# A change to a kernel

A Trainium2 kernel in Tile. Each change is traced through the code before it is run; then its result is given, and at the end why.

## The inputs

From the reference program:

~~~python
D_MODEL = 1024
BATCH = 1
SEQ = 1024
DEPTH = 1
GRID_W = 64
CTX_LEN = 256
N_FOURIER_GROUPS = 4
FOURIER_GROUP_W = 128
FOURIER_W = N_FOURIER_GROUPS * FOURIER_GROUP_W
N_HEADS = 8
QK_NOPE = 64
QK_ROPE = 32
HEAD_QK = QK_NOPE + QK_ROPE
V_DIM = 64
Q_LORA = 256
KV_LORA = 128
MLA_W = N_HEADS * V_DIM
N_BRANCH = 2
D_FF = 4 * D_MODEL
D_IN = FOURIER_W + Q_LORA + KV_LORA + QK_ROPE + N_BRANCH * D_MODEL
ROPE_THETA = 10000.0
Q_BLOCK = 128
EPS = 1e-6
kernel_name = "hybrid_fourier_mla_dit_block"
_drawn_inputs = setup_inputs
def setup_inputs(seed: int = 0) -> dict:
    key = jax.random.key(seed)
    ks = jax.random.split(key, 24)
    D, L = D_MODEL, DEPTH
    def w(k, shape, fan_in, mult=1.0):
        return jax.random.normal(k, shape, jnp.float32) * (mult * fan_in ** -0.5)
    def gain(k, shape):
        return 1.0 + 0.05 * jax.random.normal(k, shape, jnp.float32)
    return {
        "x": jax.random.normal(ks[0], (BATCH, SEQ, D), jnp.float32),
        "c": jax.random.normal(ks[1], (BATCH, D), jnp.float32),
        "ctx": jax.random.normal(ks[2], (BATCH, CTX_LEN, D), jnp.float32),
        "c_ctx": jax.random.normal(ks[3], (D,), jnp.float32),
        "ada_w": w(ks[4], (L, D, 6 * D), D, 0.5),
        "ada_b": 0.02 * jax.random.normal(ks[5], (L, 6 * D), jnp.float32),
        "norm1_g": gain(ks[6], (L, D)),
        "norm2_g": gain(ks[7], (L, D)),
        "w_in": w(ks[8], (L, D, D_IN), D),
        "b_gate": 0.02 * jax.random.normal(ks[9], (L, N_BRANCH * D), jnp.float32),
        "w_fourier": w(ks[10], (L, FOURIER_W, D), FOURIER_W),
        "q_norm_g": gain(ks[11], (L, Q_LORA)),
        "w_qb": w(ks[12], (L, Q_LORA, N_HEADS * HEAD_QK), Q_LORA),
        "kv_norm_g": gain(ks[13], (L, KV_LORA)),
        "w_kvb": w(ks[14], (L, KV_LORA, N_HEADS * (QK_NOPE + V_DIM)), KV_LORA),
        "q_gain": gain(ks[15], (L, HEAD_QK)),
        "k_gain": gain(ks[16], (L, HEAD_QK)),
        "w_mla_o": w(ks[17], (L, MLA_W, D), MLA_W),
        "w_out": w(ks[18], (L, D, D), D),
        "w_up": w(ks[19], (L, D, D_FF), D),
        "w_down": w(ks[20], (L, D_FF, D), D_FF),
    }
def setup_inputs(seed=0):
    import zlib
    import numpy as np
    out = dict(_drawn_inputs(seed))
    spreads = {}
    factors = {'ctx': 8.0,
     'c_ctx': 6.662,
     'norm1_g': 7.972,
     'b_gate': 23.109,
     'q_norm_g': 8.0,
     'w_qb': 3.945,
     'kv_norm_g': 8.0,
     'q_gain': 8.0,
     'k_gain': 8.0,
     'norm2_g': 4.965}
    for name, (base, spread) in spreads.items():
        noise = np.random.default_rng([zlib.crc32(name.encode()), seed]).standard_normal(out[name].shape)
        drawn = base * np.exp(spread * noise) if base else spread * noise
        out[name] = __import__('jax').numpy.asarray(drawn.astype(out[name].dtype))
    for name, factor in factors.items():
        out[name] = (out[name] * factor).astype(out[name].dtype)
    return out
~~~

## The kernel

This version passes the check below. Parts that the changes do not touch are left out, as marked.

~~~python
import math
from contextlib import ExitStack, nullcontext
import concourse.bass as bass
import concourse.tile as tile
from concourse import mybir
from concourse._compat import with_exitstack
from concourse.masks import make_identity
F32 = mybir.dt.float32
F32R = mybir.dt.float32r
F16 = mybir.dt.float16
BF16 = mybir.dt.bfloat16
I32 = mybir.dt.int32
AF = mybir.ActivationFunctionType
ALU = mybir.AluOpType
AX = mybir.AxisListType
P = 128
T = 1024
HF = 512
NC_ = 256
KB = 8
NH = 8
EPS = 1e-6
ADAB, N1G, N2G, BG, QNG, KVNG, QG, KG, KN = 0, 48, 56, 64, 80, 82, 83, 84, 85
LN_PS = 14.0 * math.log(2.0)
@with_exitstack
def hybrid_layer_kernel(ctx, tc, xT, ctxT, cvec, cctx, adaw, smalls, w_in4, w_in, w_qb, w_kvk, w_kvv, w_fo, w_f64,
                        w_mo, w_out, w_up, w_dn, tab, cch, sch, cpos, spos, alt, out):
    nc = tc.nc
    cst = ctx.enter_context(tc.tile_pool(name="cst", bufs=1))
    heap = ctx.enter_context(tc.tile_pool(name="heap", bufs=1))
    ps = ctx.enter_context(tc.tile_pool(name="ps", bufs=1, space=bass.MemoryType.PSUM))
    dp = ctx.enter_context(tc.tile_pool(name="dp", bufs=1, space=bass.MemoryType.DRAM))
    cnt = [0]
    def nm(s):
        cnt[0] += 1
        return f"{s}{cnt[0]}"
    def U(shape=(P, HF), dt=F32):
        return heap.tile(list(shape), dt, name=nm("u"), tag="u", bufs=58)
    def Tm(shape=(P, HF), dt=F32):
        return heap.tile(list(shape), dt, name=nm("t"), tag="t", bufs=8)
    def AB(shape, dt=F32):
        return heap.tile(list(shape), dt, name=nm("ab"), tag="ab", bufs=5)
    PB = {"p0": 2, "p1": 2, "p2": 2, "p4": 2}
    CYC = ["p0", "p1", "p2", "p4"]
    cyc = [0]
    def PS(tag=None, shape=(P, HF)):
        if tag is None:
            tag = CYC[cyc[0] % 4]
            cyc[0] += 1
        return ps.tile(list(shape), F32, name=nm("ps"), tag=tag, bufs=PB[tag])
    def D(shape, dt=F32):
        return dp.tile(list(shape), dt, name=nm("d"))
    def f32(ap):
        return ap.bitcast(F32)
    def mm(o, l, r, start, stop):
        return nc.tensor.matmul(o, lhsT=l, rhs=r, start=start, stop=stop)
    def mm3(o, trip, start=True, stop=True):
        n = len(trip)
        m0 = None
        for i, (lh, ll, rh, rl) in enumerate(trip):
            m = mm(o, lh, rh, start and i == 0, False)
            m0 = m0 or m
            mm(o, lh, rl, False, False)
            mm(o, ll, rh, False, stop and i == n - 1)
        return m0.ins
    def tt(o, a, b, op, eng=None):
        (eng or nc.vector).tensor_tensor(out=o, in0=a, in1=b, op=op)
    def stt(o, a, s, b, op0, op1):
        nc.vector.scalar_tensor_tensor(out=o, in0=a, scalar=s, in1=b, op0=op0, op1=op1)
    def act(o, i, f, **k):
        nc.scalar.activation(out=o, in_=i, func=f, **k)
    def split(src, h, l, eng=None):
        act(h, src, AF.Copy)
        tt(l, src, f32(h), ALU.subtract, eng)
    def wsplit(src, rows=P, cols=T, eng=None):
        raw = heap.tile([rows, cols], F32, name=nm("wr"), tag="wr", bufs=2)
        nc.sync.dma_start(out=raw, in_=src)
        h = heap.tile([rows, cols], F32R, name=nm("wh"), tag="wh", bufs=3)
        l = heap.tile([rows, cols], F32R, name=nm("wl"), tag="wl", bufs=3)
        split(raw, h, l, eng)
        return h, l
    def rchain(pin, inv, rows, n, mk):
        v = mk((rows, n))
        nc.vector.tensor_scalar(out=v, in0=pin, scalar1=inv, scalar2=EPS, op0=ALU.mult, op1=ALU.add)
        y = mk((rows, n))
        act(y, v, AF.Abs_reciprocal_sqrt)
        s = mk((rows, n))
        act(s, y, AF.Square)
        stt(v, v, -0.5, s, ALU.mult, ALU.mult)
        stt(s, v, 1.5, y, ALU.add, ALU.mult)
        return s
    sm = cst.tile([P, 86], F32, name="sm")
    nc.sync.dma_start(out=sm, in_=smalls)
    ones = cst.tile([P, P], F32, name="ones")
    nc.vector.memset(ones, 1.0)
    onesr = cst.tile([P, P], F32R, name="onesr")
    act(onesr, ones, AF.Copy)
    ident = cst.tile([P, P], F32, name="ident")
    make_identity(nc, ident)
    adam = cst.tile([P, 48], F32, name="adam")
    adac = cst.tile([P, 16], F32, name="adac")
    ax = cst.tile([P, 8], F32, name="ax")
    ac = cst.tile([P, 8], F32, name="ac")
    ax2 = cst.tile([P, 8], F32, name="ax2")
    g1h = cst.tile([P, 8], F32, name="g1h")
    bg2 = cst.tile([P, 16], F32, name="bg2")
    nc.vector.tensor_scalar_mul(out=bg2, in0=sm[:, BG:BG + 16], scalar1=0.5)
    qgs = cst.tile([P, 1], F32, name="qgs")
    nc.vector.tensor_scalar_mul(out=qgs, in0=sm[:, QG:QG + 1], scalar1=96.0 ** -0.5)
    lnps = cst.tile([P, 1], F32, name="lnps")
    nc.vector.memset(lnps, LN_PS)
    selq = cst.tile([P, 15], F32, name="selq")
    nc.vector.memset(selq, 0.0)
    nc.vector.memset(selq[:, 7:8], 1.0)
    selk = cst.tile([P, 14], F32, name="selk")
# ... lines 116 to 118 left out
    def ada(sil, blk, col, mk="wr"):
        bias = sm[:, ADAB + blk:ADAB + blk + 1]
        if mk == "u":
            for i in range(2):
                raw = U()
                nc.sync.dma_start(out=raw, in_=adaw[blk][:, i * HF:(i + 1) * HF])
                junk = Tm((P, HF), BF16)
                nc.vector.tensor_tensor_reduce(out=junk, in0=raw, in1=sil[i], scale=1.0,
                                               scalar=col if i else bias, op0=ALU.mult, op1=ALU.add, accum_out=col)
            return
        raw = AB((P, T)) if mk == "ab" else heap.tile([P, T], F32, name=nm("wr"), tag="wr", bufs=2)
        nc.sync.dma_start(out=raw, in_=adaw[blk])
        junk = Tm((P, T), BF16)
        nc.vector.tensor_tensor_reduce(out=junk, in0=raw, in1=sil, scale=1.0, scalar=bias,
                                       op0=ALU.mult, op1=ALU.add, accum_out=col)
    def stats_mm(o, sqs):
        for i, s in enumerate(sqs):
            mm(o, ones, s, i == 0, i == len(sqs) - 1)
    def modul(xk, a, R, b, h, l, n=HF, pool=False):
        t = Tm((P, n))
        stt(t, xk, a, R, ALU.mult, ALU.mult)
        if pool:
            act(t, t, AF.Identity, bias=b)
            split(t, h, l, nc.gpsimd)
            return
        act(h, t, AF.Identity, bias=b)
        stt(l, t, b, f32(h), ALU.add, ALU.subtract)
    gate_d = [[D([P, HF]) for _ in range(2)] for _ in range(16)]
    wq_d = [[D([96, HF]) for _ in range(2)] for _ in range(NH)]
    CN = [HF, HF, NC_]
    CO = [0, HF, T]
    wk_d = [D([P, T + NC_]) for _ in range(4)]
    kro_d = D([32, T + NC_])
    rq_d = [D([8, HF]) for _ in range(2)]
    rk_d = D([8, T + NC_])
    p_d = [D([P, 514]) for _ in range(2)] + [D([4, 514])]
    q_d = [D([P, HF]) for _ in range(2)]
    events = []
    def at(t, fn):
        cnt[0] += 1
        events.append((t, cnt[0], fn))
    def advance(t):
        while True:
            e = min((e for e in events if e[0] <= t), default=None)
            if e is None:
                return
            events.remove(e)
            e[2]()
    MANUAL = {mybir.EngineType.PE, mybir.EngineType.SP, mybir.EngineType.DVE, mybir.EngineType.Activation,
              mybir.EngineType.Pool}
    rows = [U((1, HF)) for _ in range(4)]
    sil = heap.tile([P, T], F32, name="sil", tag="sil", bufs=1)
    silc = U(), U()
    xs = [[U() for _ in range(KB)] for _ in range(2)]
    hxh = [[None, None] for _ in range(KB)]
    hxl = [[None, None] for _ in range(KB)]
    wk8 = [None] * KB
    R01 = [None, None]
    acc4 = [[None] * 4 for _ in range(2)]
    def silu_rows():
        for i in range(4):
            nc.sync.dma_start(out=rows[i], in_=(cvec, cctx)[i // 2][:, i % 2 * HF:(i % 2 + 1) * HF])
    def silu_of(i):
        p = PS(("p0", "p1")[i // 2])
        mm(p, ones[0:1, :], rows[i], True, True)
        act(sil[:, i * HF:(i + 1) * HF] if i < 2 else silc[i - 2], p, AF.Silu)
    def stat_plan(half, ts):
        x = {}
        def sq(j):
            x[j] = [Tm(), Tm()]
            for i in range(2):
                act(x[j][i], xs[half][2 * j + i], AF.Square)
        def mms(j):
            if j == 0:
                x["p"] = PS("p2")
            mm(x["p"], ones, x[j][0], j == 0, j == 3)
        def c1():
            x["v"], x["y"], x["s"] = U(), U(), U()
            nc.vector.tensor_scalar(out=x["v"], in0=x["p"], scalar1=1.0 / T, scalar2=EPS, op0=ALU.mult, op1=ALU.add)
        def c2():
            act(x["y"], x["v"], AF.Abs_reciprocal_sqrt)
            act(x["s"], x["y"], AF.Square)
        def c3():
            stt(x["v"], x["v"], -0.5, x["s"], ALU.mult, ALU.mult)
            stt(x["s"], x["v"], 1.5, x["y"], ALU.add, ALU.mult)
            R01[half] = x["s"]
        for j in range(4):
            at(ts[j], lambda j=j: sq(j))
            at(ts[j] + 1.2, lambda j=j: tt(x[j][0], x[j][0], x[j][1], ALU.add))
            at(ts[j] + 1.9, lambda j=j: mms(j))
        at(ts[3] + 2.6, c1)
        at(ts[3] + 3.3, c2)
        at(ts[3] + 4.9, c3)
    def ada_plan(k, t):
        raw = {}
        def load(i):
            raw[i] = AB((P, T))
            nc.sync.dma_start(out=raw[i], in_=adaw[8 - 8 * i + k])
        def red(i):
            blk = 8 - 8 * i + k
            junk = Tm((P, T), BF16)
            nc.vector.tensor_tensor_reduce(out=junk, in0=raw[i], in1=sil, scale=1.0,
                                           scalar=sm[:, ADAB + blk:ADAB + blk + 1], op0=ALU.mult, op1=ALU.add,
                                           accum_out=adam[:, blk:blk + 1])
            if i == 0:
                stt(ax[:, k:k + 1], adam[:, 8 + k:9 + k], 1.0, sm[:, N1G + k:N1G + k + 1], ALU.add, ALU.mult)
        for i in range(2):
            at(t + 1.46 * i - DL, lambda i=i: load(i))
            at(t + 1.46 * (i + 1), lambda i=i: red(i))
    wpair = [None]
    def w_plan(k, t):
        x = {}
        def load():
            x["r"] = Tm()
            nc.sync.dma_start(out=x["r"], in_=w_in4[k])
        def high():
            if k < 6:
                if k % 2 == 0:
                    wpair[0] = (heap.tile([P, 2, HF], F32R, name=nm("wh"), tag="wh", bufs=3),
                                heap.tile([P, 2, HF], F32R, name=nm("wl"), tag="wl", bufs=3))
                wk8[k] = wpair[0][0][:, k % 2], wpair[0][1][:, k % 2]
            else:
                wk8[k] = U(dt=F32R), U(dt=F32R)
            act(wk8[k][0], x["r"], AF.Copy)
        at(t - DL, load)
        at(t + 0.8, high)
        at(t + 1.5, lambda: tt(wk8[k][1], x["r"], f32(wk8[k][0]), ALU.subtract, nc.gpsimd))
    def hx_plan(k, half, t, tm):
        x = {}
        def scale():
            x["t"] = Tm()
            stt(x["t"], xs[half][k], ax[:, k:k + 1], R01[half], ALU.mult, ALU.mult)
        def high():
            hxh[k][half], hxl[k][half] = U(dt=F32R), U(dt=F32R)
            act(x["t"], x["t"], AF.Identity, bias=adam[:, k:k + 1])
            act(hxh[k][half], x["t"], AF.Copy)
        def low():
            tt(hxl[k][half], x["t"], f32(hxh[k][half]), ALU.subtract, nc.gpsimd if half else nc.vector)
        def prod():
            wh, wl = wk8[k]
            for b, tag in enumerate(("p0", "p1", "p2", "p4")):
                if k == 0:
                    acc4[half][b] = PS(tag)
                mm3(acc4[half][b], [(wh[:, b * P:(b + 1) * P], wl[:, b * P:(b + 1) * P], hxh[k][half],
                                     hxl[k][half])], k == 0, k == KB - 1)
        at(t, scale)
        at(t + 0.7, high)
        at(t + 2, low)
        at(tm, prod)
    DL = 3.5
    at(-1, silu_rows)
    for i in range(4):
        at(2.6 + 0.9 * i, lambda i=i: silu_of(i))
    for half, base in ((0, 2.6), (1, 12.2)):
        for k in range(KB):
            at(base + 0.73 * k - DL, lambda half=half, k=k: nc.sync.dma_start(
                out=xs[half][k], in_=xT[k][:, half * HF:(half + 1) * HF]))
        stat_plan(half, [base + 1.46 * (j + 1) + 0.6 for j in range(4)])
    for k in range(KB):
        t = 8.5 if k == 0 else 18 + 3.64 * (k - 1)
        ada_plan(k, t)
        w_plan(k, t + 2.9)
        for half in range(2):
            ta = 14.6 if k == 0 and half == 0 else 21.7 + 5.1 * max(k - 1, 0) + 2.5 * half - (0.5 if k == 0 else 0)
            hx_plan(k, half, ta, ta + 3)
    with tc.manual_schedule(engines=MANUAL):
        advance(1000)
    def wlist(w):
        return [w[0][:, k * P:(k + 1) * P] for k in range(KB)], [w[1][:, k * P:(k + 1) * P] for k in range(KB)]
    def blk_mm(o, w, ah, al):
        wh, wl = w if isinstance(w[0], list) else wlist(w)
        mm3(o, [(wh[k], wl[k], ah[k], al[k]) for k in range(len(ah))])
    hx_h = [[hxh[k][hf] for k in range(KB)] for hf in range(2)]
    hx_l = [[hxl[k][hf] for k in range(KB)] for hf in range(2)]
    kvl_h, kvl_l = [None] * 3, [None] * 3
    ql_h = [[None] * 2, [None] * 2]
    ql_l = [[None] * 2, [None] * 2]
    krsq = [None] * 3
    def copy_out(pt, n, mk):
        raw = mk((P, n))
        act(raw, pt[:, :n], AF.Copy)
        return raw
    def kv_evac(raw, c):
        n = CN[c]
        sq = Tm((P, n))
        act(sq, raw, AF.Square)
        pst = PS("p0")
        mm(pst[:, :n], ones, sq, True, True)
        R = rchain(pst[:, :n], 1.0 / P, P, n, Tm)
        stt(raw, raw, sm[:, KVNG:KVNG + 1], R, ALU.mult, ALU.mult)
        kvl_h[c], kvl_l[c] = U((P, n), F32R), U((P, n), F32R)
        split(raw, kvl_h[c], kvl_l[c])
    def kr_evac(pt, c):
        n = CN[c]
        sq = U((P, n))
        act(sq[64:96], pt[64:96, :n], AF.Square)
        krsq[c] = sq
        o = Tm((P, n))
        if c < 2:
            t2 = Tm((P, n))
            tb = Tm()
            nc.sync.dma_start(out=tb, in_=tab[:, c * HF:(c + 1) * HF])
            stt(o[64:96], pt[64:96, :n], sm[64:96, KG:KG + 1], tb[64:96], ALU.mult, ALU.mult)
            stt(t2[64:96], pt[96:128, :n], sm[96:128, KG:KG + 1], tb[96:128], ALU.mult, ALU.mult)
            tt(o[64:96], o[64:96], t2[64:96], ALU.add)
        else:
            nc.vector.tensor_scalar_mul(out=o[64:96], in0=pt[64:96, :n], scalar1=sm[64:96, KG:KG + 1])
        nc.sync.dma_start(out=kro_d[:, CO[c]:CO[c] + n], in_=o[64:96])
    def ql_evac(pts, c):
        raws, sqs = pts, []
        for raw in raws:
            sq = Tm()
            act(sq, raw, AF.Square)
            sqs.append(sq)
        pst = PS("p0")
        stats_mm(pst, sqs)
        R = rchain(pst, 1.0 / 256, P, HF, Tm)
        for i in range(2):
            stt(raws[i], raws[i], sm[:, QNG + i:QNG + i + 1], R, ALU.mult, ALU.mult)
            ql_h[c][i], ql_l[c][i] = U(dt=F32R), U(dt=F32R)
            split(raws[i], ql_h[c][i], ql_l[c][i])
    kvr = [copy_out(acc4[c][0], HF, U) for c in range(2)]
    for c in range(2):
        kr_evac(acc4[c][1], c)
    qlr = [[copy_out(p, HF, U) for p in acc4[c][2:4]] for c in range(2)]
    for c in range(2):
        kv_evac(kvr[c], c)
        ql_evac(qlr[c], c)
    ccht = cst.tile([P, 65], F32, name="ccht")
    nc.sync.dma_start(out=ccht, in_=cch)
    scht = cst.tile([P, 64], F32, name="scht")
    nc.sync.dma_start(out=scht, in_=sch)
    Ah, Al = AB((P, 4, 260), F32R), AB((P, 4, 260), F32R)
    Bh, Bl = AB((P, 4, 256), F32R), AB((P, 4, 256), F32R)
    a5 = U((1, 2, 260), F32R)
    gcyc = [0]
    def gtag():
        gcyc[0] += 1
        return ("p0", "p1")[gcyc[0] % 2]
    def f_group(g):
        w = wsplit(w_in[4 + g])
        pts = []
        for hf in (1, 0):
            p = PS(gtag())
            blk_mm(p, w, hx_h[hf], hx_l[hf])
            pts.append(p)
            if hf == 1:
                f1 = Tm()
                act(f1, p, AF.Copy)
        p0 = pts[1]
        fe, fo = Tm(), Tm()
        act(fe[:, 0:1], p0[:, 0:1], AF.Copy)
        nc.gpsimd.memset(fo[:, 0:1], 0.0)
        tt(fe[:, 1:], p0[:, 1:], f1[:, 1:], ALU.add)
        tt(fo[:, 1:], p0[:, 1:], f1[:, 1:], ALU.subtract)
        pa, pb = PS("p2"), PS("p2")
        pav = pa[:, 0:260].rearrange("p (n c) -> p n c", c=65)
        pbv = pb[:, 0:256].rearrange("p (n c) -> p n c", c=64)
        p5 = PS("p1")
        mm(p5[0:1, 0:65], f1[:, 0:1], ccht, True, True)
        for n in range(4):
            mm(pav[:, n], fe[:, n * P:(n + 1) * P], ccht, True, True)
            mm(pbv[:, n], fo[:, n * P:(n + 1) * P], scht, True, True)
        for o, i in ((Ah[:, :, g * 64:(g + 1) * 64], pav[:, :, 0:64]), (Ah[:, :, 256 + g:257 + g], pav[:, :, 64:65]),
                     (Bh[:, :, g * 64:(g + 1) * 64], pbv),
                     (a5[:, 0, g * 64:(g + 1) * 64], p5[0:1, 0:64]), (a5[:, 0, 256 + g:257 + g], p5[0:1, 64:65])):
            act(o, i, AF.Copy)
        for o, i, h in ((Al[:, :, g * 64:(g + 1) * 64], pav[:, :, 0:64], Ah[:, :, g * 64:(g + 1) * 64]),
                        (Al[:, :, 256 + g:257 + g], pav[:, :, 64:65], Ah[:, :, 256 + g:257 + g]),
                        (Bl[:, :, g * 64:(g + 1) * 64], pbv, Bh[:, :, g * 64:(g + 1) * 64]),
                        (a5[:, 1, g * 64:(g + 1) * 64], p5[0:1, 0:64], a5[:, 0, g * 64:(g + 1) * 64]),
                        (a5[:, 1, 256 + g:257 + g], p5[0:1, 64:65], a5[:, 0, 256 + g:257 + g])):
            tt(o, i, f32(h), ALU.subtract)
    def gate(i, after=(None, None)):
        w = wsplit(w_in[8 + i])
        for hf in range(2):
            p = PS("p4")
            with (tc.issue_after(after[hf]) if after[hf] is not None else nullcontext()):
                blk_mm(p, w, hx_h[hf], hx_l[hf])
            g = heap.tile([P, HF], F32, name=nm("g"), tag="g", bufs=1)
            act(g, p, AF.Tanh, scale=0.5, bias=bg2[:, i:i + 1])
            nc.sync.dma_start(out=gate_d[i][hf], in_=g)
    def dft_c():
        th, tl = [], []
        for n in range(4):
            raw = Tm((P, 514))
            nc.sync.dma_start(out=raw, in_=cpos[n])
            h, l = U((P, 514), F32R), U((P, 514), F32R)
            split(raw, h, l)
            th.append(h)
            tl.append(l)
        raw = Tm((1, 514))
        nc.sync.dma_start(out=raw, in_=alt)
        ar = Tm((1, 514), F32R)
        act(ar, raw, AF.Copy)
        for m, (lo, hi) in enumerate(((0, 128), (128, 256), (256, 260))):
            M = hi - lo
            s = Tm((M, 514))
            for c0, c1 in ((0, 258), (258, 514)):
                p = PS("p2")
                o = p[0:M, 0:c1 - c0]
                mm3(o, [(Ah[:, n, lo:hi], Al[:, n, lo:hi], th[n][:, c0:c1], tl[n][:, c0:c1]) for n in range(4)],
                    True, False)
                mm(o, a5[:, 0, lo:hi], ar[:, c0:c1], False, False)
                mm(o, a5[:, 1, lo:hi], ar[:, c0:c1], False, True)
                act(s[:, c0:c1], o, AF.Copy)
            nc.sync.dma_start(out=p_d[m], in_=s)
    def dft_s():
        th, tl = [], []
        for n in range(4):
            raw = Tm()
            nc.sync.dma_start(out=raw, in_=spos[n])
            h, l = U((P, HF), F32R), U((P, HF), F32R)
            split(raw, h, l)
            th.append(h)
            tl.append(l)
        for m in range(2):
            p = PS("p2")
            mm3(p, [(Bh[:, n, m * P:(m + 1) * P], Bl[:, n, m * P:(m + 1) * P], th[n], tl[n]) for n in range(4)])
            s = Tm()
            act(s, p, AF.Copy)
            nc.sync.dma_start(out=q_d[m], in_=s)
    def context():
        for k in range(KB):
            ada(silc, 8 + k, adac[:, 8 + k:9 + k], "u")
            stt(ac[:, k:k + 1], adac[:, 8 + k:9 + k], 1.0, sm[:, N1G + k:N1G + k + 1], ALU.add, ALU.mult)
            ada(silc, k, adac[:, k:k + 1], "u")
            yield
        cr = []
        pst = PS("p0")
        for j in range(4):
            c = U((P, 2, NC_))
            for i in range(2):
                nc.sync.dma_start(out=c[:, i], in_=ctxT[2 * j + i])
            cr.append(c)
            sq = Tm((P, 2, NC_))
            act(sq, c, AF.Square)
            for i in range(2):
                mm(pst[:, :NC_], ones, sq[:, i], j == 0 and i == 0, j == 3 and i == 1)
        R = rchain(pst[:, :NC_], 1.0 / T, P, NC_, Tm)
        yield
        hch, hcl = [], []
        for j in range(4):
            h, l = U((P, 2, NC_), F32R), U((P, 2, NC_), F32R)
            for i in range(2):
                k = 2 * j + i
                modul(cr[j][:, i], ac[:, k:k + 1], R, adac[:, k:k + 1], h[:, i], l[:, i], NC_)
                hch.append(h[:, i])
                hcl.append(l[:, i])
        for b, ev in ((0, kv_evac), (1, kr_evac)):
            w = wsplit(w_in[b])
            p = PS("p2")
            blk_mm(p[:, :NC_], w, hch, hcl)
            ev(copy_out(p, NC_, Tm) if ev is kv_evac else p, 2)
            yield
    VT = [None] * 5
    inv8 = cst.tile([P, 8], F32, name="inv8")
    def kv_prep():
# ... lines 477 to 480 left out
        s8 = cst.tile([P, 8], F32, name="s8")
        nc.vector.tensor_reduce(out=s8, in_=sq.rearrange("p (h d) -> p h d", d=64), op=ALU.add, axis=AX.X)
        p8 = PS("p0")
        mm(p8[:, 0:8], ones, s8, True, True)
        nc.vector.tensor_scalar(out=s8, in0=p8[:, 0:8], scalar1=float(P), scalar2=1e-30, op0=ALU.mult, op1=ALU.max)
        act(s8, s8, AF.Sqrt)
        nc.vector.tensor_single_scalar(out=inv8.bitcast(I32), in_=s8.bitcast(I32), scalar=0x7F800000,
# ... lines 488 to 491 left out
        tt(wv.rearrange("p (h d) -> p h d", d=64), wv.rearrange("p (h d) -> p h d", d=64),
           s8.unsqueeze(2).broadcast_to([P, 8, 64]), ALU.mult)
        wvh, wvl = U(dt=F32R), U(dt=F32R)
        split(wv, wvh, wvl)
        wk = Tm()
        nc.sync.dma_start(out=wk, in_=w_kvk)
        wkh, wkl = U(dt=F32R), U(dt=F32R)
        split(wk, wkh, wkl)
        yield
        for j in range(5):
            VT[j] = AB((P, 2, 8, 129), F16)
            nc.gpsimd.memset(VT[j][:, :, :, 64:65], 1.0)
            for i in range(2):
                tb = 2 * j + i
                c, o = tb // 4, (tb % 4) * P
                p = PS("p2")
                mm3(p, [(kvl_h[c][:, o:o + P], kvl_l[c][:, o:o + P], wvh, wvl),])
                pv = p.rearrange("p (h d) -> p h d", d=64)
                act(VT[j][:, i, :, 0:64], pv, AF.Copy)
                tt(VT[j][:, i, :, 65:129], pv, VT[j][:, i, :, 0:64], ALU.subtract)
            yield
        for c in range(3):
            n = CN[c]
            pst = PS("p0")
            mm(pst[0:8, :n], ones[64:96, 0:8], krsq[c][64:96, :], True, False)
            for pr in range(4):
                p = PS("p2")
                mm3(p[:, :n], [(wkh[:, pr * P:(pr + 1) * P], wkl[:, pr * P:(pr + 1) * P], kvl_h[c], kvl_l[c])])
                sq = Tm((P, n))
                act(sq, p[:, :n], AF.Square)
                mm(pst[0:8, :n], selk[:, 6 - 2 * pr:14 - 2 * pr], sq, False, pr == 3)
                w = Tm((P, n))
                act(w, p[:, :n], AF.Copy, scale=sm[:, KN:KN + 1])
                nc.sync.dma_start(out=wk_d[pr][:, CO[c]:CO[c] + n], in_=w)
                if pr % 2 == 1:
                    yield
            r = rchain(pst[0:8, :n], 1.0 / 96, 8, n, Tm)
            nc.sync.dma_start(out=rk_d[:, CO[c]:CO[c] + n], in_=r)
    qmarks = []
    def q_weights():
        wqh, wql = [], []
        for i in range(4):
            raw = U()
            nc.sync.dma_start(out=raw, in_=w_qb[i])
            h, l = U(dt=F32R), U(dt=F32R)
            split(raw, h, l)
            wqh.append(h)
            wql.append(l)
        q_w.extend([wqh, wql])
    def q_prep():
        start, one, stat, fin = q_chunk(0, "p0")
        start()
        for h in range(NH):
            qmarks.append(one(h))
            stat(h)
            yield
        fin()
    q_w = []
    def q_chunk(c, tag):
        x = {}
        def start():
            x["s"] = PS(tag)
            x["t"] = U()
            nc.sync.dma_start(out=x["t"], in_=tab[:, c * HF:(c + 1) * HF])
        def one(h):
            wqh, wql = q_w
            tb = x["t"]
            p = PS("p2")
            trip = []
            for kb in range(2):
                o = (h % 2) * 256 + kb * P
                trip.append((wqh[h // 2][:, o:o + P], wql[h // 2][:, o:o + P], ql_h[c][kb], ql_l[c][kb]))
            m = mm3(p, trip)
            sq = x[h] = Tm()
            act(sq[0:96], p[0:96], AF.Square)
            w = Tm()
            stt(w[0:96], p[0:96], qgs[0:96], tb[0:96], ALU.mult, ALU.mult)
            t2 = Tm()
            stt(t2[64:96], p[96:128], qgs[96:128], tb[96:128], ALU.mult, ALU.mult)
            tt(w[64:96], w[64:96], t2[64:96], ALU.add, nc.gpsimd)
            nc.sync.dma_start(out=wq_d[h][c], in_=w[0:96])
            return m
        def stat(h):
            mm(x["s"][0:8], selq[0:96, 7 - h:15 - h], x[h][0:96], h == 0, h == NH - 1)
        def fin():
            r = rchain(x["s"][0:8], 1.0 / 96, 8, HF, Tm)
            nc.sync.dma_start(out=rq_d[c], in_=r)
        return start, one, stat, fin
    def ada_rest(b0, b1):
        for blk in range(b0, b1):
            col = adam[:, blk:blk + 1]
            if blk % 3 == 0:
                pr = cst.tile([P, 2], F32, name="pr", bufs=2)
                for i in range(2):
                    raw = U()
                    nc.sync.dma_start(out=raw, in_=adaw[blk][:, i * HF:(i + 1) * HF])
                    tt(raw, raw, sil[:, i * HF:(i + 1) * HF], ALU.mult, nc.gpsimd)
                    act(raw, raw, AF.Copy, accum_out=pr[:, i:i + 1])
                stt(col, pr[:, 0:1], sm[:, ADAB + blk:ADAB + blk + 1], pr[:, 1:2], ALU.add, ALU.add)
            else:
                ada([sil[:, i * HF:(i + 1) * HF] for i in range(2)], blk, col, "u")
            yield
    cx = context()
    for g in range(4):
        f_group(g)
        next(cx)
        next(cx)
    for _ in cx:
        pass
    ag = ada_rest(16, 40)
    dft_c()
    for _ in range(4):
        next(ag)
    dft_s()
    for i, _ in enumerate(kv_prep()):
        next(ag, None)
        if i == 6:
            q_weights()
    khs = [[U((97, CN[c]), F32R) for c in range(3)] for _ in range(2)]
    kls = [[U((108, 514), F32R) for c in range(3)] for _ in range(2)]
    for a in range(2):
        for c in range(3):
            for o in range(0, CN[c], P):
                tt(khs[a][c][96:97, o:o + P], ones[96:97, :], ones[96:97, :], ALU.mult, nc.gpsimd)
    qhs = [[None, None] for _ in range(NH)]
    qls = [[None, None] for _ in range(NH)]
    nid = cst.tile([P, P], F32, name="nid")
    nc.vector.tensor_scalar_mul(out=nid, in0=ident, scalar1=-1.0)
    def hat(w, r, h, l, ts):
        at(ts[0], lambda: tt(w(), w(), r(), ALU.mult, nc.gpsimd))
        at(ts[1], lambda: act(h(), w(), AF.Copy))
        at(ts[2], lambda: tt(l(), w(), f32(h()), ALU.subtract))
    def khats(h, t0):
        b = h % 2
        x = {}
        def load(c):
            n = CN[c]
            if c == 0:
                x["r"] = heap.tile([P, T], F32, name=nm("sil"), tag="sil", bufs=1)
                nc.sync.dma_start(out=x["r"][0:96], in_=rk_d[h:h + 1, 0:T].broadcast_to([96, T]))
            x[c] = U((96, 2, n) if c == 2 else (96, 1, n))
            nc.sync.dma_start(out=x[c][0:64, 0], in_=wk_d[h // 2][b * 64:b * 64 + 64, CO[c]:CO[c] + n])
            nc.sync.dma_start(out=x[c][64:96, 0], in_=kro_d[:, CO[c]:CO[c] + n])
            if c == 2:
                nc.sync.dma_start(out=x[c][:, 1], in_=rk_d[h:h + 1, T:].broadcast_to([96, n]))
        for c in range(3):
            n = CN[c]
            at(t0 - 4 + 0.5 * c, lambda c=c: load(c))
            hat(lambda c=c: x[c][:, 0],
                lambda c=c: x[2][:, 1] if c == 2 else x["r"][0:96, c * HF:(c + 1) * HF],
                lambda c=c: khs[b][c][0:96], lambda c=c, n=n: kls[b][c][0:96, 0:n],
                (t0 - 1.5 + c, t0 + 0.5 + 0.7 * c, t0 + 1.5 + 0.7 * c))
    def qhats(h, c, ts):
        x = {}
        def load():
            x["w"], x["r"] = U((96, HF)), U((96, HF))
            nc.sync.dma_start(out=x["w"], in_=wq_d[h][c])
            nc.sync.dma_start(out=x["r"], in_=rq_d[c][h:h + 1, :].broadcast_to([96, HF]))
        def mk():
            qhs[h][c] = U((97, HF), F32R)
            qls[h][c] = U((96, HF), F32R)
        at(ts[0], load)
        at(ts[2], mk)
        hat(lambda: x["w"], lambda: x["r"], lambda: qhs[h][c][0:96], lambda: qls[h][c], ts[1:])
    def smax(h, c, ts):
        kh = khs[h % 2]
        x = {}
        def part(i):
            qb, kc = i // 3, i % 3
            n = CN[kc]
            if i == 0:
                x["mx"] = cst.tile([P, 4, 3], F32, name="mx", bufs=2)
            p = PS("p0")
            mm(p[:, :n], qhs[h][c][0:96, qb * P:(qb + 1) * P], kh[kc][0:96], True, True)
            nc.vector.reduce_max(out=x["mx"][:, qb, kc:kc + 1], in_=p[:, :n], axis=AX.X)
        def diag():
            m4 = cst.tile([P, 4], F32, name="m4", bufs=2)
            nc.vector.reduce_max(out=m4, in_=x["mx"], axis=AX.X)
            x["dg"] = Tm((P, 4, P), F32R)
            tt(x["dg"], nid.unsqueeze(1).broadcast_to([P, 4, P]), m4.unsqueeze(2).broadcast_to([P, 4, P]), ALU.mult)
        def rows():
            x["p"] = PS("p0")
            mm(x["p"], onesr, x["dg"].rearrange("p a b -> p (a b)"), True, True)
        for i in range(12):
            at(ts[i], lambda i=i: part(i))
        at(ts[11] + 0.05, diag)
        at(ts[12], rows)
        at(ts[12] + 0.3, lambda: act(qhs[h][c][96:97, :], x["p"][96:97, :], AF.Copy))
    Ph, Pl, Qh, Ql = [], [], [], []
    def fmap_prep(t0):
        for i, (src, n, hs, ls) in enumerate(((p_d[0], 514, Ph, Pl), (p_d[1], 514, Ph, Pl), (q_d[0], HF, Qh, Ql),
                                              (q_d[1], HF, Qh, Ql))):
            x = {}
            def load(x=x, src=src, n=n):
                x["r"] = Tm((P, n))
                nc.sync.dma_start(out=x["r"], in_=src)
            def high(x=x, hs=hs, ls=ls, n=n):
                hs.append(U((P, n), F32R))
                ls.append(U((P, n), F32R))
                act(hs[-1], x["r"], AF.Copy)
            at(t0 + 2 * i, load)
            at(t0 + 2 * i + 3, high)
            at(t0 + 2 * i + 4, lambda x=x, hs=hs, ls=ls, i=i: tt(ls[i % 2], x["r"], f32(hs[i % 2]), ALU.subtract))
    P4 = kls[0][2]
    W4 = kls[0][0:2]
    def stack(src, n, lo, o, t):
        x = {}
        def load():
            x["r"], x["a"] = Tm((4, n)), Tm((108, n))
            nc.sync.dma_start(out=x["r"], in_=src)
            for i in range(3):
                if i != lo:
                    nc.sync.dma_start(out=x["a"][96 + 4 * i:100 + 4 * i], in_=src)
        def high():
            x["h"] = Tm((4, n), F32R)
            act(x["h"], x["r"], AF.Copy)
# ... lines 708 to 712 left out
    for i in range(3):
        src = w_f64[:, i * HF:(i + 1) * HF] if i < 2 else p_d[2]
        stack(src, HF if i < 2 else 514, 2 if i < 2 else 1, W4[i] if i < 2 else P4, 20.3 + 40 * i)
    att = [None, None]
    at_d = [[D([P, HF]) for _ in range(2)] for _ in range(4)]
# ... lines 718 to 720 left out
    NS = len(steps)
    pps = {}
    pvs = {}
    HB = 3
    NB, NQ = 6, 2
    PB_, QI = -23, 1.6
    QL = 14
    QS = 1.5
    GS, GE = PB_, 134
    FS, FE = 136, 186
    FP = 121
    def score(n):
# ... lines 733 to 740 left out
        pp = heap.tile([P, 2, HF], F16, name=nm("pp"), tag="pp", bufs=5)
        act(pp[:, 0], p, AF.Exp, bias=lnps)
        act(p32, p, AF.Exp, bias=lnps)
        pps[n] = pp
        at(n + 1.1, lambda: tt(pp[:, 1], p32, pp[:, 0], ALU.subtract, nc.vector if n % 3 == 0 else nc.gpsimd))
    def weigh(n, low):
        if not 0 <= n < NS:
            return
        h, c, kb = steps[n]
        pp = pps.pop(n) if low else pps[n]
        if kb == 0 and not low:
            pvs[h, c] = [PS("p2", (P, 2, 256)) for _ in range(2)]
        for qb in range(4):
            o_ = pvs[h, c][qb // 2][:, qb % 2]
            v = VT[kb // 2][:, kb % 2, h]
            if low:
                mm(o_[:, 0:65], pp[:, 1, qb * P:(qb + 1) * P], v[:, 0:65], False, kb == 9 and qb % 2 == 1)
            else:
                mm(o_[:, 0:129], pp[:, 0, qb * P:(qb + 1) * P], v, kb == 0 and qb % 2 == 0, False)
        if not (low and kb == 9):
            return
        pv = pvs.pop((h, c))
        if h % 2 == 0:
            att[c] = U((P, 4, P))
        for j in range(2):
            rs = cst.tile([P, 2, 1], F32, name="rs", bufs=2)
# ... lines 767 to 775 left out
    def att_tr(cb, c, t):
        p = PS("p0")
        for qb in range(4):
            nc.tensor.transpose(out=p[:, qb * P:(qb + 1) * P], in_=att[c][:, qb, :], identity=ident)
        if cb == 3:
            attTh[cb][c], attTl[cb][c] = U(dt=F32R), U(dt=F32R)
            split(p, attTh[cb][c], attTl[cb][c])
            return
        o = Tm()
        at(t + 0.35, lambda: nc.vector.tensor_copy(out=o, in_=p))
        at(t + 1, lambda: nc.sync.dma_start(out=at_d[cb][c], in_=o))
    def staged_split(raw, h, l, ts):
        for i in range(2):
            sl = slice(i * HF, (i + 1) * HF)
            at(ts[i], lambda sl=sl: act(h()[:, sl], raw()[:, sl], AF.Copy))
            at(ts[2 + i], lambda sl=sl: tt(l()[:, sl], raw()[:, sl], f32(h()[:, sl]), ALU.subtract))
    def gates_plan(ids):
        seq = [(i, hf) for i in ids[:-2] for hf in range(2)] + [(i, hf) for hf in range(2) for i in ids[-2:]]
        npc = KB * len(seq)
        def tp(p):
            return GS + (p + 0.5) * (GE - GS) / npc
        ws, acc = {}, {}
        for i in ids:
            t = tp(KB * seq.index((i, 0)))
            x = ws[i] = {}
            def load(i=i, x=x):
                x["r"] = heap.tile([P, T], F32, name=nm("wr"), tag="wr", bufs=2)
                nc.sync.dma_start(out=x["r"], in_=w_in[8 + i])
            def mk(x=x):
                x["h"] = heap.tile([P, T], F32R, name=nm("wh"), tag="wh", bufs=3)
                x["l"] = heap.tile([P, T], F32R, name=nm("wl"), tag="wl", bufs=3)
# ... lines 807 to 809 left out
        def piece(n, k):
            i, hf = seq[n]
            if k == 0:
                acc[n] = PS("p4")
            ks = slice(k * P, (k + 1) * P)
            mm3(acc[n], [(ws[i]["h"][:, ks], ws[i]["l"][:, ks], hx_h[hf][k], hx_l[hf][k])], k == 0, k == KB - 1)
        def done(n, t):
            i, hf = seq[n]
            g = heap.tile([P, HF], F32, name=nm("g"), tag="g", bufs=1)
            act(g, acc.pop(n), AF.Tanh, scale=0.5, bias=bg2[:, i:i + 1])
            at(t + 1, lambda: nc.sync.dma_start(out=gate_d[i][hf], in_=g))
# ... lines 821 to 826 left out
    def fmap_plan():
        def tp(p):
            return FS + (p + 0.5) * (FE - FS) / 64
        wf = [{} for _ in range(4)]
        for dp_ in range(4):
            t = tp(16 * dp_)
            x = wf[dp_]
            def load(dp_=dp_, x=x):
                x["r"] = heap.tile([P, 2, HF], F32, name=nm("wr"), tag="wr", bufs=2)
                nc.sync.dma_start(out=x["r"], in_=w_fo[dp_].rearrange("p (a c) -> p a c", a=2))
            def mk(x=x):
                x["h"] = heap.tile([P, 2, HF], F32R, name=nm("wh"), tag="wh", bufs=3)
                x["l"] = heap.tile([P, 2, HF], F32R, name=nm("wl"), tag="wl", bufs=3)
            def comb(i, x=x):
                x[i] = Tm()
                tt(x[i], x["r"][:, 0], x["r"][:, 1], (ALU.add, ALU.subtract)[i], nc.gpsimd)
# ... lines 843 to 855 left out
            def comb():
                tt(yf[0], us[:, 0:512], pvv, ALU.subtract)
                tt(yf[1][:, 1:], us[:, 1:512], vs[:, 1:], ALU.add, nc.gpsimd)
                nc.vector.tensor_copy(out=yf[1][:, 0:1], in_=us[:, 512:513])
# ... lines 860 to 888 left out
    def at_load(cb, c, t):
        x = {}
        def load():
            x["r"] = U()
            nc.sync.dma_start(out=x["r"], in_=at_d[cb][c])
        def high():
            attTh[cb][c], attTl[cb][c] = U(dt=F32R), U(dt=F32R)
            act(attTh[cb][c], x["r"], AF.Copy)
        at(t, load)
        at(t + 4, high)
        at(t + 5, lambda: tt(attTl[cb][c], x["r"], f32(attTh[cb][c]), ALU.subtract))
    for h in range(NH):
        t0 = 20 * (h - 1)
        qhats(h, 0, [t0 + t for t in ((-6.5, -4, -3, -2) if h else (-6.5, -2, 0, 1))])
        khats(h, t0)
        qhats(h, 1, [t0 + t for t in ((6, 9, 10, 11) if h else (QL, QL + 3, QL + 4, QL + 5))])
        for c in range(2):
            ts = [t0 + 3.6 + 9 * c + 0.75 * i if h or not c else QS + 0.5 * i for i in range(12)]
            smax(h, c, ts + [ts[-1] + (2.1 if h or not c else 1.2)])
    fmap_prep(FP)
    gates_plan(list(range(NB + NQ, 16)))
# ... lines 910 to 945 left out
    advance(PB_)
    with tc.manual_schedule(engines={mybir.EngineType.PE}):
        advance(FE + 30)
    yh = [[None, None] for _ in range(KB)]
    yl = [[None, None] for _ in range(KB)]
    for d in range(KB):
        if d % 2 == 0:
            wo = wsplit(w_mo[d // 2])
        w0 = (d % 2) * 512
        for c in range(2):
            tf = yfs[d][c]
            ta = Tm()
            nc.sync.dma_start(out=ta, in_=gate_d[8 + d][c])
            pa = PS()
            mm3(pa, [(wo[0][:, w0 + kb * P:w0 + (kb + 1) * P], wo[1][:, w0 + kb * P:w0 + (kb + 1) * P],
                      attTh[kb][c], attTl[kb][c]) for kb in range(4)])
            stt(ta, ta, 1.0, pa, ALU.add, ALU.mult)
            tt(tf, tf, ta, ALU.add)
            yh[d][c], yl[d][c] = U(dt=F32R), U(dt=F32R)
            split(tf, yh[d][c], yl[d][c])
# ... lines 966 to 969 left out
    def out_proj(c):
        ss = AB((P, HF))
        for d in range(KB):
            w = wsplit(w_out[d])
            p = PS()
            blk_mm(p, w, [yh[k][c] for k in range(KB)], [yl[k][c] for k in range(KB)])
            xr = Tm()
            late[0] = nc.sync.dma_start(out=xr, in_=xT[d][:, c * HF:(c + 1) * HF]).ins
            x1[d][c] = U()
            stt(x1[d][c], p, g1h[:, d:d + 1], xr, ALU.mult, ALU.add)
            if d == 0:
                act(ss, x1[d][c], AF.Square)
            else:
                sq = Tm()
                act(sq, x1[d][c], AF.Square)
                tt(ss, ss, sq, ALU.add, nc.gpsimd if d < 6 else nc.vector)
        pst = PS()
        mm(pst, ones, ss, True, True)
        R = rchain(pst, 1.0 / T, P, HF, lambda s: AB(s))
        return R
    def h2_make(c, R):
        for k in range(KB):
            h, l = U(dt=F32R), U(dt=F32R)
            modul(x1[k][c], ax2[:, k:k + 1], R, adam[:, 24 + k:25 + k], h, l)
            h2h[c][k], h2l[c][k] = h, l
    for c in range(2):
        R = out_proj(c)
        h2_make(c, R)
    sil = heap.tile([P, T], F32, name="sil2", tag="sil", bufs=1)
    with tc.issue_after(late[0]):
        nc.sync.dma_start(out=sil, in_=cvec.broadcast_to([P, T]))
    act(sil, sil, AF.Silu)
    for _ in ada_rest(40, 48):
        pass
    CH = 4
    for f0 in range(0, 32, CH):
        hh = [[None, None] for _ in range(CH)]
        hl = [None] * CH
        for f in range(CH):
            w = wsplit(w_up[f0 + f])
            hl[f] = AB((P, 2, HF), F32R)
            for c in range(2):
# ... lines 1012 to 1019 left out
        for dq in range(4):
            w = wsplit(w_dn[f0 // CH * 4 + dq])
            for dd in range(2):
                d = 2 * dq + dd
# ... lines 1024 to 1031 left out
def _layout(i):
# ... lines 1033 to 1044 left out
    def cols(v):
        return v.reshape(-1, 128).T
    def gcol(g):
        return np.concatenate([g, g[64:][rot]]).reshape(128, 1)
    o["smalls"] = np.concatenate([
        cols(a["ada_b"][0]), cols(a["norm1_g"][0]), cols(a["norm2_g"][0]), cols(a["b_gate"][0]),
        cols(a["q_norm_g"][0]), cols(a["kv_norm_g"][0]), gcol(a["q_gain"][0]), gcol(a["k_gain"][0]),
        np.concatenate([a["k_gain"][0][:64]] * 2).reshape(128, 1)], axis=1)
    w = a["w_in"][0]
    kr = w[:, 896:928]
    blocks = [w[:, 768:896], np.concatenate([np.zeros((1024, 64), f), kr, kr[:, rot]], axis=1), w[:, 512:640],
              w[:, 640:768]] + [w[:, 128 * g:128 * g + 128] for g in range(4)] + \
             [w[:, 928 + 128 * g:1056 + 128 * g] for g in range(16)]
    def tiles(bl):
        return np.stack([b.reshape(-1, 128, b.shape[1]).transpose(1, 0, 2).reshape(128, -1) for b in bl])
    o["w_in"] = tiles(blocks)
    o["w_in4"] = o["w_in"][:4].reshape(4, 128, 8, 128).transpose(2, 1, 0, 3).reshape(8, 128, 512)
    q = a["w_qb"][0].reshape(256, 8, 96)
    q = np.concatenate([q, q[:, :, 64:][:, :, rot]], axis=2)
# ... lines 1064 to 1081 left out
    col = np.tile(np.arange(64, dtype=f), 16)
# ... lines 1083 to 1087 left out
    s = 1.0 / math.sqrt(1024 * 128)
    o["cch"] = (np.cos(2 * np.pi * ((c[:, None] * np.arange(65)) % 128) / 128) * s).astype(f)
    o["sch"] = (np.sin(2 * np.pi * ((c[:, None] * np.arange(64)) % 128) / 128) * s).astype(f)
    n = np.arange(512)
    cp = np.zeros((512, 514))
# ... lines 1093 to 1099 left out
_NAMES = ["xT", "ctxT", "cvec", "cctx", "adaw", "smalls", "w_in4", "w_in", "w_qb", "w_kvk", "w_kvv", "w_fo", "w_f64", "w_mo",
          "w_out", "w_up", "w_dn", "tab", "cch", "sch", "cpos", "spos", "alt"]
def kernel(**inputs):
    import numpy as _np
# ... lines 1104 to 1110 left out
    for name in _NAMES:
        a = laid[name]
        arrays[f"in_{name}_dram"] = a
        args.append(nc.dram_tensor(f"in_{name}_dram", a.shape, _mybir.dt.from_np(a.dtype), kind="ExternalInput").ap())
    args.append(nc.dram_tensor("out_0_dram", (8, 128, 1024), _mybir.dt.float32, kind="ExternalOutput").ap())
    with _tile.TileContext(nc) as tc:
        hybrid_layer_kernel(tc, *args)
    r = _run(nc, [arrays], core_ids=[0])
# ... lines 1119 to 1123 left out
~~~

## The check

Each version is built for the chip and then run in the instruction-level simulator with its race detector on. The run must end, and the outputs must be finite and agree with the reference within bounds. A version can fail by a data race, a semaphore race, a deadlock, NaN or inf, wrong values, a read of memory that it has not written, or a refusal by the build. The simulator fills memory that was never written with NaN and refuses most reads of bytes that still belong to an earlier tile. Tile gives a tile its slot at its first write; tiles of one tag take their slots in the order in which the code first writes them, while other ready work may be reordered; a deadlock over slots is found when the kernel is built.

## Change 1, to the kernel above

~~~diff
--- before.py
+++ after.py
@@ -226,11 +226,12 @@
             at(t + 1.46 * i - DL, lambda i=i: load(i))
             at(t + 1.46 * (i + 1), lambda i=i: red(i))
     wpair = [None]
+    lastw = [None]
     def w_plan(k, t):
         x = {}
         def load():
             x["r"] = Tm()
-            nc.sync.dma_start(out=x["r"], in_=w_in4[k])
+            lastw[0] = nc.sync.dma_start(out=x["r"], in_=w_in4[k]).ins
         def high():
             if k < 6:
                 if k % 2 == 0:
@@ -266,20 +267,21 @@
         at(t + 2, low)
         at(tm, prod)
     DL = 3.5
+    X0, XK, X1 = 21.9, 4.8, 1.5
     at(-1, silu_rows)
     for i in range(4):
-        at(2.6 + 0.9 * i, lambda i=i: silu_of(i))
-    for half, base in ((0, 2.6), (1, 12.2)):
+        at((2.6, 3.5, 43, 45)[i], lambda i=i: silu_of(i))
+    for half, base in ((0, 4), (1, 9.9)):
         for k in range(KB):
             at(base + 0.73 * k - DL, lambda half=half, k=k: nc.sync.dma_start(
                 out=xs[half][k], in_=xT[k][:, half * HF:(half + 1) * HF]))
         stat_plan(half, [base + 1.46 * (j + 1) + 0.6 for j in range(4)])
     for k in range(KB):
-        t = 8.5 if k == 0 else 18 + 3.64 * (k - 1)
+        t = 15.7 + 3.64 * k
         ada_plan(k, t)
         w_plan(k, t + 2.9)
         for half in range(2):
-            ta = 14.6 if k == 0 and half == 0 else 21.7 + 5.1 * max(k - 1, 0) + 2.5 * half - (0.5 if k == 0 else 0)
+            ta = X0 + XK * k + X1 * half
             hx_plan(k, half, ta, ta + 3)
     with tc.manual_schedule(engines=MANUAL):
         advance(1000)
@@ -345,9 +347,10 @@
         kv_evac(kvr[c], c)
         ql_evac(qlr[c], c)
     ccht = cst.tile([P, 65], F32, name="ccht")
-    nc.sync.dma_start(out=ccht, in_=cch)
     scht = cst.tile([P, 64], F32, name="scht")
-    nc.sync.dma_start(out=scht, in_=sch)
+    with tc.issue_after(lastw[0]):
+        nc.sync.dma_start(out=ccht, in_=cch)
+        nc.sync.dma_start(out=scht, in_=sch)
     Ah, Al = AB((P, 4, 260), F32R), AB((P, 4, 260), F32R)
     Bh, Bl = AB((P, 4, 256), F32R), AB((P, 4, 256), F32R)
     a5 = U((1, 2, 260), F32R)
@@ -356,7 +359,8 @@
         gcyc[0] += 1
         return ("p0", "p1")[gcyc[0] % 2]
     def f_group(g):
-        w = wsplit(w_in[4 + g])
+        with (tc.issue_after(lastw[0]) if g == 0 else nullcontext()):
+            w = wsplit(w_in[4 + g])
         pts = []
         for hf in (1, 0):
             p = PS(gtag())
~~~

### Trace

1. The diff, hunk by hunk.
   - `lastw`: a Python cell keeping the newest `w_in4[k]` load on the SP queue. The load's tile (tag `t`) is unchanged.
   - `X0, XK, X1 = 21.9, 4.8, 1.5`: constants for the event times.
   - `silu_of(i)`: times go from 2.6, 3.5, 4.4, 5.3 to 2.6, 3.5, 43, 45. Touches `rows`, `sil`, `silc` and PSUM tags `p0` and `p1`.
   - `xs` loads and `stat_plan`: bases go from 2.6 and 12.2 to 4 and 9.9. Touches tags `u`, `t`, `p2`.
   - `ada_plan`, `w_plan`: t becomes 15.7 + 3.64k. Touches tags `ab`, `t`, `wh`, `wl`, `u`.
   - `hx_plan`: ta becomes 21.9 + 4.8k + 1.5·half, with products at ta + 3. Touches `hxh`, `hxl`, `acc4`.
   - `ccht`, `scht` loads and the first `wsplit` of `f_group` move under `issue_after(lastw[0])`.

2. `lastw`. The loads run at t + 2.9 − 3.5 = 15.1 + 3.64k, so the last to store is k = 7 at 40.58. All events have fired by `advance(1000)`, so `lastw[0]` is an instruction, not None, when `issue_after` reads it. The added edge applies to SP instructions only. The load of k = 7 depends on nothing that follows it in the code, so the edge alone forms no cycle. In `f_group`, the `act` and the `tt` of `split` are on other engines and get no edge. Closed.

3. Statistics before use. For half 1, `sq` runs at 9.9 + 1.46(j+1) + 0.6, which is 11.96, 13.42, 14.88, 16.34. `c1` follows at 18.94, `c2` at 19.64 and `c3` at 21.24. The first `scale` of half 1 is at 23.4, after `R01[1] = x["s"]`. For half 0, `sq(3)` is at 10.44 and `c3` at 15.34, and `scale` is at 21.9. No None is read, and the data is written first.

4. Modulation before use. For k = 0, `red(0)` is at 17.16 and writes `ax[:, 0:1]`; `red(1)` is at 18.62 and writes `adam[:, 0:1]`. `scale` at 21.9 and `high` at 22.6 come after. For k = 7, `red(1)` is at 44.1 and `scale` at 55.5. The weights of k = 0 have `high` at 19.4 and the low part at 20.1, with the product at 24.9. For k = 7 these are 44.88, 45.58 and 58.5. `sil` is complete after the `silu_of(1)` event at 3.5, ahead of the first `red`. Closed by these times.

5. Is there a slot trouble in `ab`, `t` or `wh`? An `ab` tile lives from t − 3.5 to t + 1.46, and one starts about every 1.46 to 2.18 units, so at most four are open against 5 slots. Tag `t` holds about two `w_in4` tiles, a few `sq` or `hx` temporaries and `junk`, within 8. `wpair` is made at k = 0, 2, 4, giving three `wh` and three `wl` tiles for bufs=3. These close.

6. Does tag `u` stall? Four `rows` and sixteen `xs` come first, then six statistics tiles, then 4 per k of `hx`. By 43 the `hx` tiles of k = 0 to 3 are made (16) and those of half 0, k = 4 (2); `wk8` of k = 6 adds 2 at 41.24. The sum is 20 + 6 + 18 + 2 = 46, under 58 even without any release. Two `rows` now stay open until 43 and 45, but the `xs` tiles are freed one by one by `scale`. No stop here by 43.

7. PSUM, tag by tag, each with two slots. `p0`: `silu_of(0)` and `silu_of(1)` at 2.6 and 3.5, each freed by its `act`, then `acc4[0][0]` and `acc4[1][0]`. `p2`: the two statistics tiles, freed by `c1` at 13.04 and 18.94, then `acc4[*][2]`, first written at 24.9 and 26.4. `p4`: only `acc4[*][3]`. These three tags close.

8. Tag `p1`. `p = PS(("p0", "p1")[i // 2])` gives `p1` for i = 2 and 3. Before the change both were written at 4.4 and 5.3, ahead of the accumulators. Now the order of `p1` tiles is:
   - `acc4[0][1]`, first written at 21.9 + 3 = 24.9;
   - `acc4[1][1]`, first written at 26.4;
   - the tile of `silu_of(2)`, at 43;
   - the tile of `silu_of(3)`, at 45.

   With `PB = {... "p1": 2 ...}`, the first two fill the tag. Question: can one of them be released before 43?

9. `acc4[half][1]` is accumulated by `mm3(acc4[half][b], ..., k == 0, k == KB - 1)` for k = 0 to 7. The products of half 0 are at 24.9, 29.7, 34.5, 39.3, 44.1, 48.9, 53.7, 58.5; those of half 1 are 1.5 later, ending at 60.0. The final readers are `kr_evac(acc4[c][1], c)`, written after the manual block. So at 43 both tiles have four products left, plus their reads.

10. Can the `silu_of(2)` matmul step aside and let the products through? It is traced inside `with tc.manual_schedule(engines=MANUAL)`, and `MANUAL` includes PE and Activation, so PE keeps the traced order. `mm(p, ones[0:1, :], rows[i], True, True)` at 43 stands on PE before the half 0 product of k = 4 at 44.1. It needs a `p1` slot, hence the release of `acc4[0][1]`, hence the k = 7 product at 58.5 and `kr_evac`. That product is behind it on PE. The circle closes: silu matmul → release of `acc4[0][1]` → later PE products → silu matmul.

11. Does another engine break the circle? Activation is manual too: `act(silc[0], p, AF.Silu)` at 43 stands before `high` of half 1, k = 4 at 43.3, so those `hx` tiles also wait behind it. No line moves a `p1` accumulator elsewhere or evacuates it midway. The second matmul, at 45, meets the same block.

12. Remaining places. `silc` is read only in `context()`, after the manual block, so the late writing would be in order by data. `ccht` and `scht` are loaded before `f_group` reads them. No new operand breaks an engine rule. The omitted lines come later or concern other parts, and do not add slots to `p1`.

13. Weighing. The one fault is the circle over the two `p1` slots; it holds for every order that keeps the manual PE sequence, and it is met while slots are being assigned, before anything is simulated. The forecast is a deadlock reported at the build.

Verdict before the run: it deadlocks (chance of passing: 4 in 100).

### Result

The version deadlocked.

~~~text
DeadlockException: Deadlock detected!
Tile ps364_550 (needed by I-551, InstMatmult from kernel.py::56) is waiting for a slot of tag 'p1' of pool 'ps' (bufs=2); all of that tag's slots are held by ps306_332, ps312_353.
Tile wr578_1390 (needed by I-1391, InstDMACopy from kernel.py::77) is waiting for a slot of tag 'wr' of pool 'heap' (bufs=2); all of that tag's slots are held by wr496_1073, wr523_1193.
Tile wh497_1075 (needed by I-1077, InstActivation from kernel.py::71) is waiting for a slot of tag 'wh' of pool 'heap' (bufs=3); all of that tag's slots are held by wh339_444, wh443_835, wh470_955.
If the tiles on a line above must be live at the same time, raise bufs= for their tag or give some of them another tag.
  line 1120, in kernel: with _tile.TileContext(nc) as tc:
~~~

## Trying a fix

Steps 8 to 11 found this fault: `ps364_550` is the 43 row matmul on `p1`; `ps306_332` and `ps312_353` are `acc4[0][1]` and `acc4[1][1]`. The accumulators fill every PSUM tag, so retagging cannot help; both late times must precede 24.9.

~~~diff
--- before.py
+++ after.py
@@ -271,5 +271,5 @@
     at(-1, silu_rows)
     for i in range(4):
-        at((2.6, 3.5, 43, 45)[i], lambda i=i: silu_of(i))
+        at((2.6, 3.5, 20, 21)[i], lambda i=i: silu_of(i))
     for half, base in ((0, 4), (1, 9.9)):
         for k in range(KB):
~~~

At 20 and 21 tag `p1` is empty, and each Silu releases its slot before the first product at 24.9. The `rows` tiles close sooner, so tag `u` gains room. The `wr` and `wh` lines of the message should clear once the products run. What remains is a second fault that the circle hid, in the `t`, `ab` or `wh` tiles; their counts at the new times stay within the slots, so this risk is small. Chance of passing: 88 in 100.

The patched version passed the check.

The run confirms that the patched version builds and agrees in the simulator; it was not run on a chip. The patch cures the fault. It gives up the delay to 43 and 45, but 20 and 21 are still later than the old 4.4 and 5.3. The try's "both late times must precede 24.9" is too strict: the second `p1` slot is free until `acc4[1][1]` is first written at 26.4, and work after the accumulators' last reads can use `p1` too. The try's "tag `u` gains room" is wrong: the two `silc` tiles are also of tag `u` and are now first written at 20 and 21, so they take the room that `rows[2]` and `rows[3]` give back. No other printed place needs mending.

## Why change 1 failed

The deciding rule is in the code: a tag has `bufs=PB[tag]` slots, and an engine in `MANUAL` keeps the traced order. A tile that needs a slot therefore cannot be written ahead of instructions on the same engine that the release of that slot waits for. In the original kernel the events at 4.4 and 5.3 ran before any accumulator took a slot.

On a chip. The build stops while the instructions are being ordered, so no program exists and nothing reaches a chip.

The trace in hindsight. Steps 8 to 10 decided it.

Step 12 named no second fault, and none showed in the run. The patched version settles that the `issue_after` edges and the new times other than 43 and 45 build and run in the simulator.

To carry over. When work using a PSUM tag is moved later inside a manually ordered block, list the tiles of that tag by first write, and check that a slot is free or can be released without waiting for instructions that stand behind that work, or behind anything that waits for it, on an engine that keeps the traced order.
